# A change to a kernel

A Trainium2 kernel in Tile for eight cores. Each change is traced through the code before it is run; then its result is given, and at the end why.

## The inputs

From the reference program:

~~~python
D_MODEL = 2048
BATCH = 1
SEQ = 256
DEPTH = 1
MIX_WIDTH = D_MODEL
CONV_WIDTH = MIX_WIDTH // 2
CONV_GROUPS = 8
CONV_K = 3
ATTN_WIDTH = MIX_WIDTH - CONV_WIDTH
N_DIFF_HEADS = 8
DIFF_DK = ATTN_WIDTH // N_DIFF_HEADS // 2
DIFF_DV = 2 * DIFF_DK
FFN_DIM = 5632
Q_BLOCK = 128
EPS = 1e-6
IN_COLS = 3 * CONV_WIDTH + 3 * ATTN_WIDTH
kernel_name = "hybrid_conv_diffattn_macaron_block"
_drawn_inputs = setup_float32
def setup_float32(seed: int = 0) -> dict:
    key = jax.random.key(0)
    ks = jax.random.split(key, 20)
    f32 = jnp.float32
    def w(k, shape, fan_in):
        return jax.random.normal(k, shape, f32) * fan_in ** -0.5
    def gain(k, shape):
        return 1.0 + 0.05 * jax.random.normal(k, shape, f32)
    return {
        "x": jax.random.normal(ks[0], (BATCH, SEQ, D_MODEL), f32),
        "ffn1_norm": gain(ks[1], (DEPTH, D_MODEL)),
        "ffn1_w_gate": w(ks[2], (DEPTH, D_MODEL, FFN_DIM), D_MODEL),
        "ffn1_w_up": w(ks[3], (DEPTH, D_MODEL, FFN_DIM), D_MODEL),
        "ffn1_w_down": w(ks[4], (DEPTH, FFN_DIM, D_MODEL), FFN_DIM),
        "mix_norm": gain(ks[5], (DEPTH, D_MODEL)),
        "w_in": w(ks[6], (DEPTH, D_MODEL, IN_COLS), D_MODEL),
        "conv_w": w(ks[7], (DEPTH, CONV_K, CONV_WIDTH), CONV_K),
        "lambda_q1": 0.1 * jax.random.normal(ks[8], (DEPTH, DIFF_DK), f32),
        "lambda_k1": 0.1 * jax.random.normal(ks[9], (DEPTH, DIFF_DK), f32),
        "lambda_q2": 0.1 * jax.random.normal(ks[10], (DEPTH, DIFF_DK), f32),
        "lambda_k2": 0.1 * jax.random.normal(ks[11], (DEPTH, DIFF_DK), f32),
        "subln_w": gain(ks[12], (DEPTH, DIFF_DV)),
        "w_out": w(ks[13], (DEPTH, MIX_WIDTH, D_MODEL), MIX_WIDTH),
        "ffn2_norm": gain(ks[14], (DEPTH, D_MODEL)),
        "ffn2_w_gate": w(ks[15], (DEPTH, D_MODEL, FFN_DIM), D_MODEL),
        "ffn2_w_up": w(ks[16], (DEPTH, D_MODEL, FFN_DIM), D_MODEL),
        "ffn2_w_down": w(ks[17], (DEPTH, FFN_DIM, D_MODEL), FFN_DIM),
        "final_norm": gain(ks[18], (D_MODEL,)),
    }
def setup_float32(seed=0):
    import zlib
    import numpy as np
    out = dict(_drawn_inputs(seed))
    spreads = {}
    factors = {'lambda_k1': 8.0, 'lambda_q2': 8.0, 'subln_w': 2.925, 'ffn2_norm': 3.661}
    for name, (base, spread) in spreads.items():
        noise = np.random.default_rng([zlib.crc32(name.encode()), seed]).standard_normal(out[name].shape)
        drawn = base * np.exp(spread * noise) if base else spread * noise
        out[name] = __import__('jax').numpy.asarray(drawn.astype(out[name].dtype))
    for name, factor in factors.items():
        out[name] = (out[name] * factor).astype(out[name].dtype)
    return out
def setup_inputs():
    return {k: jnp.asarray(v).astype(jnp.bfloat16) for k, v in setup_float32(0).items()}
~~~

## The kernel

This version passes the check below. Parts that the changes do not touch are left out, as marked.

~~~python
import ml_dtypes
import numpy as np
from concourse import mybir
import concourse.bass as bass
ALL = [list(range(8))]
A8 = ("core_a", "core_b", "hbm")
F32 = mybir.dt.float32
BF = mybir.dt.bfloat16
I32 = mybir.dt.int32
ACTF = mybir.ActivationFunctionType
ALU = mybir.AluOpType
AX = mybir.AxisListType
ENG = mybir.EngineType
EPS = 1e-6
D = 2048
NK = 16
FF = 704
def input_shard_spec():
    return {
        "ffn1_w_gate": (None, None, A8),
        "ffn1_w_up": (None, None, A8),
        "ffn1_w_down": (None, A8, None),
        "w_in": (None, None, "core_a"),
        "w_out": (None, None, A8),
        "ffn2_w_gate": (None, None, A8),
        "ffn2_w_up": (None, None, A8),
        "ffn2_w_down": (None, None, A8),
    }
def _const_tables():
    t = np.zeros((128, 272), np.float32)
    t[:, 0:128] = np.eye(128)
    for p in range(128):
        t[p, 128 + p % 16] = 1.0
    q = np.arange(128)[:, None]
    k = np.arange(128)[None, :]
    t[:, 144:272] = np.where(k <= q, 0.0, -1e30)
    m = np.zeros((8, 128, 2), np.float32)
    m[:4, :, 0] = 1.0
    m[4:, :, 1] = 1.0
    return t.astype(ml_dtypes.bfloat16), m
class Event:
    def __init__(self):
        self.time = None
class Emitter:
    def __init__(self):
        self.t = 0.0
        self.c = 0.0
        self.eng = {}
        self.procs = []
        self.n = 0
    def spawn(self, gen, prio, at=None):
        self.n += 1
        self.procs.append([prio, self.n, self.t if at is None else at, gen])
    def prio(self, v):
        self.cur[0] = v
    def free(self, key):
        return max(0.0, self.c - self.t, self.eng[key] - self.t - 0.05)
    def left(self, more=0.0):
        return max(0.0, self.c + more - self.t)
    def run(self):
        while self.procs:
            def wake(p):
                if isinstance(p[2], Event):
                    return None if p[2].time is None else p[2].time
                return p[2]
            known = [(wake(p), p) for p in self.procs if wake(p) is not None]
            ready = [p for w, p in known if w <= self.t + 1e-9]
            if not ready:
                nxt = min(w for w, _ in known)
                self.idle(nxt - self.t)
                self.t = nxt
                continue
            p = min(ready, key=lambda p: (p[0], p[1]))
            self.c = self.t
            self.cur = p
            try:
                v = next(p[3])
            except StopIteration:
                self.procs.remove(p)
                continue
            p[2] = v if isinstance(v, Event) else self.t + v
class Timed:
    def __init__(self, em, eng, key, fixed, per):
        self.em, self.engine, self.key, self.fixed, self.per = em, eng, key, fixed, per
        em.eng[key] = 0.0
    def __getattr__(self, name):
        f = getattr(self.engine, name)
        def call(*a, **kw):
            r = f(*a, **kw)
            o = a[0] if a else kw["out"]
            if name == "tensor_reduce":
                o = a[1]
            n = 1
            for d in list(o.shape)[1:]:
                n *= int(d)
            em = self.em
            end = max(em.c + 0.12, em.eng[self.key]) + self.fixed + n * self.per
            em.eng[self.key] = em.c = end
            return r
        return call
HOP = 2.35
def kernel(tc, ins, outs):
    nc = tc.nc
    out = outs[0]
    em = Emitter()
    V = Timed(em, nc.vector, "V", 0.065, 1 / 960)
    S = Timed(em, nc.scalar, "S", 0.1, 1 / 1220)
    G, T = nc.gpsimd, nc.tensor
# ... lines 109 to 113 left out
    def sync_after(later, earlier):
        tc.add_manual_dep(later.ins, earlier.ins.name,
                          mybir.DependencyInfo(mybir.DependencyClass.Sync, mybir.DependencyReason.DATA),
                          reason="dma pacing")
# ... lines 118 to 124 left out
    ):
        def bank(h, name):
            print("PRED", name, round(em.t, 2))
            return pp.tile([128, 512], F32, tag=f"g{h}", name=name)
        def bank_bf(h, name):
            return pp.tile([128, 1024], BF, tag=f"g{h}", name=name)
        def obank(name):
            print("PRED", name, round(em.t, 2))
            return pp.tile([128, 512], F32, tag="o", name=name, bufs=1)
        def mm(o, lhsT, rhs, n, start, stop):
            T.matmul(o, lhsT=lhsT, rhs=rhs, start=start, stop=stop, skip_group_check=True)
            em.t += max(n, 50) / 1950.0
            em.c = em.t + 0.05
        def tr(o, in_, idn):
            T.transpose(o, in_, idn)
            em.t += 128 / 1950.0
            em.c = em.t + 0.05
        def hop():
            return em.left(HOP + (1.3 if clock[0] > em.c else 0.0))
        def until(t):
            return max(0.0, t - em.t)
        warm = cp.tile([128, 512], BF, name="warm")
        nc.vector.memset(warm[:], 0.0)
        tab = cp.tile([128, 272], BF, name="tab")
        vec1 = cp.tile([16, 128], BF, name="vec1")
# ... lines 150 to 152 left out
        ident = tab[:, 0:128]
        sel1 = tab[:, 128:144]
        cmask = tab[:, 144:272]
        big = [ap.tile([128, 6144], BF, name=f"big{h}") for h in range(2)]
        x_sb = [cp.tile([128, D], BF, name=f"x{h}") for h in range(2)]
# ... lines 158 to 161 left out
        fin_t = [ap.tile([128, 8, 129], F32, name=f"fin{h}") for h in range(2)]
# ... lines 163 to 168 left out
        arrive = {}
        clock = [1.6]
        gate = [None]
        def wload(out_ap, in_ap, nbytes, key=None, depth=3):
            d = nc.sync.dma_start(out=out_ap, in_=in_ap)
            if len(pace) >= depth + 8:
                sync_after(d, pace[-depth])
            if gate[0] is not None:
                sync_after(d, gate[0])
                gate[0] = None
            pace.append(d)
            clock[0] += nbytes / 330e3
            if key is not None:
                arrive[key] = clock[0] + 0.9
            return d
        def load_gu(f, first=False, depth=3, which=range(8)):
# ... lines 185 to 187 left out
            for i in which:
                w = wp.tile([128, 2, 2, FF], BF, tag=f"gu{i}", name=f"gu{i}_{f}")
                ks = [(0, 1), (1, 2)] if first and i == 0 else [(0, 2)]
                for lo, hi in ks:
                    n = 128 * (hi - lo) * FF * 2
                    wload(w[:, lo:hi, 0, :], wg[:, 2 * i + lo:2 * i + hi, :], n, None, depth)
                    wload(w[:, lo:hi, 1, :], wu[:, 2 * i + lo:2 * i + hi, :], n, (f, "gu", 2 * i + lo), depth)
                    arrive[(f, "gu", 2 * i + hi - 1)] = arrive[(f, "gu", 2 * i + lo)]
                tiles.append(w)
            return tiles
        clock[0] += 3.2
        gu1 = load_gu("ffn1", True)
        vecs = cp.tile([128, 128], BF, name="vecs")
# ... lines 201 to 208 left out
        selown = cp.tile([128, 16], BF, name="selown")
        nc.gpsimd.dma_start(out=selown[:], in_=tab_d[:, bass.ds(pid_g * 16, 16)])
        msk = cp.tile([128, 2], F32, name="msk")
        nc.gpsimd.dma_start(out=msk[:], in_=msk_d[bass.ds(pid_g, 1), :, :].rearrange("a p c -> (a p) c"))
        lamv = cp.tile([128, 4, 64], BF, name="lamv")
        for i, n in enumerate(["lambda_q1", "lambda_k1", "lambda_q2", "lambda_k2"]):
            nc.gpsimd.dma_start(out=lamv[:, i, :], in_=ins[n][:, :].to_broadcast([128, 64]))
        gfin = cp.tile([128, 256], BF, name="gfin")
        nc.gpsimd.dma_start(out=gfin[:],
                            in_=ins["final_norm"][bass.ds(pid_g * 256, 256)].unsqueeze(0).to_broadcast([128, 256]))
        wd1_t = wp.tile([128, 6, D], BF, tag="wd", name="wd1")
        wdv = ins["ffn1_w_down"][0]
        for k in range(6):
            n = 128 if k < 5 else 64
            wload(wd1_t[0:n, k, :], wdv[128 * k:128 * k + n, :], n * D * 2, ("wd1", k))
        win = wp.tile([128, 4, 4, 3, 256], BF, name="win")
        wi_v = ins["w_in"][0].rearrange("(kk k p) (j c) -> kk p k j c", p=128, k=4, j=3)
        off = nc.sync.snap((pid_s % 4) * 256)
        for j in range(3):
            for kk in range(4):
                wload(win[:, kk, :, j, :], wi_v[kk, :, :, j, bass.ds(off, 256)], 128 * 4 * 256 * 2, ("win", j))
        wo = wp.tile([128, 16, 256], BF, name="wo")
        wov = ins["w_out"][0].rearrange("(k p) c -> p k c", p=128)
        for i in range(2):
            wload(wo[:, 8 * i:8 * i + 8, :], wov[:, 8 * i:8 * i + 8, :], 128 * D * 2, ("wo", i))
        late = {}
        def load_wd2(part):
            if part == 0:
                late["wd"] = wp.tile([128, 8, 6, 256], BF, tag="wd", name="wd2")
            w = late["wd"]
            v = ins["ffn2_w_down"][0]
            for r in range(4 * part, 4 * part + 4):
                wload(w[:, r, 0:5, :], v[r * FF:r * FF + 640, :].rearrange("(c p) n -> p c n", p=128), 128 * 5 * 512, None, 2)
            if part == 1:
                wload(w[0:64, :, 5, :], v.rearrange("(r q) n -> q r n", q=FF)[640:704, :, :], 64 * 8 * 512, ("wd2", 0))
        ones_f = cp.tile([128, 128], F32, name="ones_f")
        nc.vector.memset(ones_f[:], 1.0)
        g1T = cp.tile([128, 16], F32, name="g1T")
        epsD = cp.tile([128, 1], F32, name="epsD")
        nc.vector.memset(epsD[:], EPS)
        gT = cp.tile([128, 32], F32, name="gT")
        sel25 = cp.tile([128, 16], BF, name="sel25")
        qz = [ap.tile([128, 2, 2, 128], BF, name=f"qz{h}") for h in range(2)]
        aT1 = [ap.tile([128, 6, 128], BF, tag=f"aT{h}", name=f"aT_{h}") for h in range(2)]
        for h in range(2):
            G.memset(qz[h][:], 0.0)
            G.memset(aT1[h][64:128, 5, :], 0.0)
        kT = ap.tile([128, 2, 256], BF, name="kT")
        u = ap.tile([128, 2, 258], BF, name="u")
        G.memset(u[:], 0.0)
        v_sb = [ap.tile([128, 2, 128], BF, name=f"v{h}") for h in range(2)]
        rB = {(n, h): ap.tile([128, 128], F32, name=f"rB_{n}{h}") for n in ("x", "f1", "mx") for h in range(2)}
        rc = {(n, h): ap.tile([128, 1], F32, name=f"rc_{n}{h}") for n in ("x", "mx") for h in range(2)}
        ssr = [ap.tile([8, 128], F32, name=f"ssr{h}") for h in range(2)]
        x2 = [ap.tile([128, 2, 128], F32, name=f"x2_{h}") for h in range(2)]
        xtok = [ap.tile([128, 256], F32, name=f"xtok{h}") for h in range(2)]
        xres = [ap.tile([128, 8, 2, 16], F32, name=f"xres{h}") for h in range(2)]
        wb = pp.tile([128, 512], F32, tag="w", name="warm_ps", bufs=1)
        def warmup(n):
            for i in range(n):
                T.matmul(wb[:, 0:256], lhsT=warm[:, 0:128], rhs=warm[:, 0:256], start=True, stop=True, skip_group_check=True)
        def idle(gap):
            n = int((gap * 0.75 - 0.15) / 0.131)
            if n > 0 and em.t > 5.0:
                warmup(n)
        em.idle = idle
        warmup(12)
        def load_g1():
            ps = bank_bf(1, "ps_vec1")
            T.transpose(ps[:, 0:16], vec1[:], ident[0:16, 0:16])
            V.tensor_copy(g1T[:], ps[:, 0:16])
        def rsqrt(dst, src, n, p, w, nm):
            xs = sp.tile([128, 16], F32, tag="nr_x", name=f"nrx_{nm}")[0:p, 0:w]
            t = sp.tile([128, 16], F32, tag="nr_t", name=f"nrt_{nm}")[0:p, 0:w]
            V.tensor_scalar(xs, src, 1.0 / n, EPS, op0=ALU.mult, op1=ALU.add)
            yield em.left()
            V.tensor_scalar(dst.bitcast(I32), xs.bitcast(I32), -0.5, float(0x5F3759DF), op0=ALU.mult, op1=ALU.add)
            yield em.left()
            for _ in range(2):
# ... lines 288 to 290 left out
                yield em.left()
                V.scalar_tensor_tensor(dst, t, 1.5, dst, op0=ALU.add, op1=ALU.mult)
                yield em.left()
        def rsqrt16(cols, n, nm):
            xs = [sp.tile([128, 1], F32, tag=f"nc_x{i}", name=f"ncx_{nm}{i}") for i in range(len(cols))]
            ws = [sp.tile([128, 1], F32, tag=f"nc_w{i}", name=f"ncw_{nm}{i}") for i in range(len(cols))]
            def step(f):
                c0 = em.c
                for (d, s_), x, w in zip(cols, xs, ws):
                    em.c = c0
                    f(d, s_, x[:], w[:])
                return em.left()
            yield step(lambda d, s_, x, w: V.tensor_scalar(x, s_, 1.0 / n, EPS, op0=ALU.mult, op1=ALU.add))
            yield step(lambda d, s_, x, w: V.tensor_scalar(d.bitcast(I32), x.bitcast(I32), -0.5, float(0x5F3759DF),
                                                           op0=ALU.mult, op1=ALU.add))
            for c in (-3.0, -12.0):
                yield step(lambda d, s_, x, w: V.tensor_scalar(w, x, d, d, op0=ALU.mult, op1=ALU.mult))
                yield step(lambda d, s_, x, w: V.scalar_tensor_tensor(d, w, c, d, op0=ALU.add, op1=ALU.mult))
        gmix = cp.tile([128, NK, 16], F32, name="gmix")
        lr = cp.tile([128, 8], F32, name="lr")
        nlam = cp.tile([128, 1], F32, name="nlam")
        subl = cp.tile([128, 1], F32, name="subl")
        cdiag = cp.tile([128, 3, 2, 128], BF, name="cdiag")
        identf = cp.tile([128, 128], F32, name="identf")
        def late_consts():
            ps = pp.tile([128, 1024], BF, tag="o", name="ps_vec", bufs=1)
            T.transpose(ps[:, 0:128], vecs[:], ident)
            V.tensor_copy(gT[:], ps[:, 0:32])
            V.tensor_copy(gmix[:], gT[:, 0:16].unsqueeze(2).to_broadcast([128, NK, 16]))
            lp = sp.tile([128, 2, 64], F32, name="lp", bufs=1)
# ... lines 321 to 333 left out
        def spread(n, h):
            dg = sp.tile([128, 128], F32, tag="dgf", name=f"dgf_{n}{h}")
            V.tensor_scalar(dg[:], ident, rc[(n, h)][:, 0:1], None, op0=ALU.mult)
            yield em.left(3.0 if n == "x" else 0.3)
            b = obank(f"sp_{n}{h}")
            mm(b[:, 0:128], ones_f[:], dg[:], 512, True, True)
            V.tensor_copy(rB[(n, h)][:], b[:, 0:128])
            rbev[(n, h)].time = em.c
        hT1 = {}
        ht_ready = {}
        def first_norm(h):
            x = x_sb[h]
            hT = sp.tile([128, NK, 128], BF, tag="part", bufs=3, name=f"hT1_{h}")
            hT1[h] = hT
            ss = sp.tile([128, 8], F32, tag="ss", name=f"ss{h}")
# ... lines 349 to 366 left out
            def stats():
                for q4 in range(4):
                    j1 = sp.tile([128, 256], F32, tag="sq", name=f"j1{h}{q4}")
                    S.activation(j1[:].bitcast(BF), x[:, 512 * q4:512 * q4 + 512], ACTF.Square, accum_out=ss[:, q4:q4 + 1])
                    yield em.free("S")
                V.tensor_reduce(ss[:, 4:5], ss[:, 0:4], axis=AX.X, op=ALU.add)
                yield from rsqrt16([(rc[("x", h)][:], ss[:, 4:5])], D, f"x{h}")
                V.tensor_scalar(rc[("x", h)][:], rc[("x", h)][:], 0.0625, None, op0=ALU.mult)
                yield from spread("x", h)
            em.spawn(stats(), -1, at=em.t + 2.0)
        def swiglu_evac(*a):
            ev = Event()
            em.spawn(swiglu_gen(ev, *a), 0, at=em.c)
            return ev
        def swiglu_gen(ev, g, u_, r, dst, p, w, nm):
# ... lines 382 to 385 left out
            def v3(a):
                return a if w == 128 else a.rearrange("p (c t) -> p c t", t=128)
            tm = sp.tile([128, w], F32, tag=f"tm{w}", name=f"tm_{nm}", bufs=3)[0:p, :]
            th = sp.tile([128, w], F32, tag=f"th{w}", name=f"th_{nm}", bufs=3)[0:p, :]
            V.tensor_tensor(v3(tm), v3(g), rb, op=ALU.mult)
            S.activation(th, tm, ACTF.Tanh, scale=0.5)
            yield em.free("V")
            V.scalar_tensor_tensor(tm, th, 1.0, tm, op0=ALU.add, op1=ALU.mult)
            yield em.free("V")
            V.tensor_tensor(dst, v3(tm), v3(u_), op=ALU.mult)
            ev.time = em.c
        def gate_up1(h):
            w, aT, f = gu1, aT1[h], "ffn1"
            while (h, 3) not in ht_ready:
                yield 0.05
            t = hT1[h]
            r_ = ("x", h)
            bs = [bank(h, f"{n}_f1{h}") for n in "gut"]
            evs = []
            def tiles(g, k):
                wk, r = w[k // 2][:, k % 2, :, :], t[:, k, :]
                if g < 2:
                    for gu_ in range(2):
                        for i in range(2):
                            c = 2 * g + i
                            mm(bs[g][:, gu_ * 256 + i * 128:gu_ * 256 + i * 128 + 128], wk[:, gu_, c * 128:c * 128 + 128], r,
                               128, k == 0 and gu_ == 0 and i == 0, k == NK - 1)
                else:
                    for i in range(2):
                        mm(bs[2][:, i * 128:i * 128 + 128], wk[:, i, 512:640], r, 128, k == 0 and i == 0, k == NK - 1)
            def tails(lo, hi):
                for k in range(lo, hi):
                    for i in range(2):
                        mm(bs[2][64 * i:64 * i + 64, 256:384], w[k // 2][:, k % 2, i, 640:704], t[:, k, :], 72,
                           False, k == NK - 1)
            def evac(g):
                b = bs[g]
                if g < 2:
                    evs.append(swiglu_evac(b[:, 0:256], b[:, 256:512], r_, aT[:, 2 * g:2 * g + 2, :], 128, 256, f"a{g}_f1{h}"))
                else:
                    evs.append(swiglu_evac(b[:, 0:128], b[:, 128:256], r_, aT[:, 4, :], 128, 128, f"b_f1{h}"))
                    evs.append(swiglu_evac(b[0:64, 256:384], b[64:128, 256:384], r_, aT[0:64, 5, :], 64, 128, f"c_f1{h}"))
            split = NK if h == 0 else 10
            for k in range(split):
                ta = max(arrive[(f, "gu", k)], ht_ready[(h, k // 4)] + 0.1)
                if ta > em.t:
                    yield ta - em.t
# ... lines 433 to 438 left out
            if h == 1:
                yield until(arrive[(f, "gu", 15)])
            for g in range(2):
                for k in range(split, NK):
# ... lines 443 to 446 left out
                tiles(2, k)
                if k % 2:
                    yield 0
            tails(8, NK)
            evac(2)
            for e in evs:
                yield e
        h2_sent = [Event(), Event()]
        def after(evs, f, *a):
            for e in (evs if isinstance(evs, tuple) else (evs,)) + (h2_sent[1],):
                yield e
            f(*a)
        def gate_up2(h, send):
            w, aT, f = late["gu"], aT1[h], "ffn2"
            t = hag2[h]
            r_ = ("mx", h)
            for g in range(2):
                b = bank(h, f"gu{g}_f2{h}")
                for k in range(NK):
                    ta = arrive[(f, "gu", k)]
                    if ta > em.t:
                        yield ta - em.t
                    wk, r = w[k // 2][:, k % 2, :, :], t[:, k // 2, (k % 2) * 128:(k % 2) * 128 + 128]
                    for gu_ in range(2):
                        for i in range(2):
                            c = 2 * g + i
                            mm(b[:, gu_ * 256 + i * 128:gu_ * 256 + i * 128 + 128], wk[:, gu_, c * 128:c * 128 + 128], r,
                               128, k == 0 and gu_ == 0 and i == 0, k == NK - 1)
                    yield 0
                ev = swiglu_evac(b[:, 0:256], b[:, 256:512], r_, aT[:, 2 * g:2 * g + 2, :], 128, 256, f"g{g}_f2{h}")
            em.spawn(after(ev, send, 0), 0)
            b = bank(h, f"gu2_f2{h}")
            for k in range(NK):
                wk, r = w[k // 2][:, k % 2, :, :], t[:, k // 2, (k % 2) * 128:(k % 2) * 128 + 128]
                for i in range(2):
                    mm(b[:, i * 128:i * 128 + 128], wk[:, i, 512:640], r, 128, k == 0 and i == 0, k == NK - 1)
                if k % 2:
                    yield 0
            ev1 = swiglu_evac(b[:, 0:128], b[:, 128:256], r_, aT[:, 4, :], 128, 128, f"b_f2{h}")
            b3 = bank(h, f"gu3_f2{h}")
            for k in range(NK):
                wk, r = w[k // 2][:, k % 2, :, :], t[:, k // 2, (k % 2) * 128:(k % 2) * 128 + 128]
                for i in range(2):
                    mm(b3[64 * i:64 * i + 64, 0:128], wk[:, i, 640:704], r, 64, k == 0, k == NK - 1)
            ev2 = swiglu_evac(b3[0:64, 0:128], b3[64:128, 0:128], r_, aT[0:64, 5, :], 64, 128, f"c_f2{h}")
            em.spawn(after((ev1, ev2), send, 1), 0)
            yield 0
        def down1(h, part):
            aT = aT1[h]
            r_ = rc[("x", h)][:, 0:1]
            def one(b, n, k):
                p = 64 if k == 5 else 128
                mm(b[:], aT[0:p, k, :], wd1_t[0:p, k, n * 512:n * 512 + 512], 512, k == 0, k == 5)
            def evac(b, n):
                sl = slice(n * 512, n * 512 + 512)
                if n % 2 == 0:
                    V.tensor_scalar(part[:, sl], b[:], r_, None, op0=ALU.mult)
                else:
                    S.activation(part[:, sl], b[:], ACTF.Copy, scale=r_)
            yield rbev[("x", h)]
            if h == 0:
                bs = [obank(f"o0_f1{h}")] + [bank(h, f"o{n}_f1{h}") for n in range(1, 4)]
                for k in range(4):
                    ta = arrive[("wd1", k)]
                    if ta > em.t:
                        yield ta - em.t
                    for n in range(4):
                        one(bs[n], n, k)
                        yield 0
                ta = arrive[("wd1", 5)]
                if ta > em.t:
                    yield ta - em.t
                for n in range(4):
# ... lines 520 to 523 left out
                    yield 0
            else:
                for n in range(4):
                    b = bank(h, f"o{n}_f1{h}")
                    for k in range(6):
                        one(b, n, k)
                        if k % 2 == 1 and k < 5:
                            yield 0
                    evac(b, n)
# ... lines 533 to 538 left out
        ) as cc:
            sems = list(cc.sems)
            def xchg(dst, src, **kw):
                s1 = sems.pop()
                inc = cc.remote_dma_broadcast_einops(dst, src, remote_sem=s1, **kw)
                cc.wait_inc(s1, inc, acquire=[dst])
            def f1_exchange(h):
# ... lines 546 to 551 left out
                for c in range(NK):
                    mm(b[:, c * 16:c * 16 + 16], xs[:, c * 128:c * 128 + 128], selown[:], 16, c == 0, False)
                em.c = late[("p_ready", h)]
                yield hop()
                for c in range(NK):
                    mm(b[:, c * 16:c * 16 + 16], r[:, c * 128:c * 128 + 128], sel25[:], 16, False, c == NK - 1)
                hh = sp.tile([128, 256], BF, tag="hh", name=f"hh_{nm}")
                V.tensor_tensor(hh[:], b[:, 0:256], gmix[:].rearrange("p c t -> p (c t)"), op=ALU.mult)
                xchg(hag1[h], hh[:], repeat="R p f -> S p R f")
                c0 = em.c
                sq = sp.tile([128, 256], F32, tag="sq", name=f"sq_{nm}")
                S.activation(sq[:], b[:, 0:256], ACTF.Square)
                c1 = em.c
                y = sp.tile([128, 256], F32, tag="y1", name=f"y_{nm}")
                S.copy(y[:], b[:, 0:256])
                em.c = c1
                rd = sp.tile([128, 16], F32, tag="rd", name=f"rd_{nm}")
                V.tensor_reduce(rd[:], sq[:].rearrange("p (c t) -> p t c", t=16), axis=AX.X, op=ALU.add)
                def stats():
                    yield 0
                    b2 = obank(f"st_{nm}")
                    mm(b2[:, 0:16], ones_f[:], rd[:], 100, True, True)
                    se = sp.tile([128, 16], F32, tag="se", name=f"se_{nm}")
                    yield from rsqrt(se[:], b2[:, 0:16], D, 128, 16, nm)
                    xchg(rB[("f1", h)][:].rearrange("p (r t) -> p r t", r=8), se[:], repeat="R p f -> S p R f")
                    if h == 0:
                        gate[0] = cc.last_trigger
                        clock[0] = max(clock[0], em.c)
                        late["gu"] += load_gu("ffn2", which=range(4))
                    xchg(xres[h][:].rearrange("p r i t -> p r (i t)"), y[:].rearrange("p (s f) -> p s f", s=8),
                         rearrange="R p S f -> S p R f")
                    rbev[("f1", h)].time = em.c + 1.4
                em.spawn(stats(), 0, at=em.c)
                em.c = c0
                yield hop()
            def attn_head(h, i, fin, ob, vr):
                q = qz[h]
                nk = 128 * (h + 1)
                sb = bank(h, f"sc{h}{i}")
                for c2 in range(2):
                    o = sb[:, c2 * 256:c2 * 256 + nk]
                    mm(o, q[:, i, c2, :], kT[:, i, 0:nk], nk, c2 == 0, False)
                    mm(sb[:, c2 * 256 + nk - 128:c2 * 256 + nk], ident, cmask, 128, False, c2 == 1)
                mx = sp.tile([128, 8], F32, tag=f"mx{i}", name=f"mx{h}{i}")
                pr_ = sp.tile([128, 2, 256], BF, tag=f"pr{i}", name=f"pr{h}{i}", bufs=1)
                dg = sp.tile([128, 2, 128], BF, tag=f"dg{i}", name=f"dg{h}{i}", bufs=1)
                V.tensor_reduce(mx[:, 0:2], sb[:].rearrange("p (c k) -> p c k", c=2)[:, :, 0:nk], axis=AX.X, op=ALU.max,
                                negate=True)
                yield em.free("S")
                for c2 in range(2):
                    S.activation(pr_[:, c2, 0:nk], sb[:, c2 * 256:c2 * 256 + nk], ACTF.Exp,
                                 bias=mx[:, c2:1 + c2], accum_out=mx[:, 4 + c2:5 + c2])
                yield em.free("V")
                V.reciprocal(mx[:, 6:8], mx[:, 4:6])
                V.tensor_scalar(dg[:, 0, :], ident, mx[:, 6:7], None, op0=ALU.mult)
                V.tensor_scalar(dg[:, 1, :], ident, mx[:, 7:8], nlam[:, 0:1], op0=ALU.mult, op1=ALU.mult)
                yield em.left()
                ab = bank(h, f"ab{h}{i}")
                for kb in range(h + 1):
                    for c2 in range(2):
                        mm(ab[:, kb * 128:kb * 128 + 128], pr_[:, c2, kb * 128:kb * 128 + 128], dg[:, c2, :], 128,
                           kb == 0 and c2 == 0, c2 == 1)
                aTb = sp.tile([128, 2, 128], BF, tag=f"aTb{i}", name=f"aTb{h}{i}", bufs=1)
                V.tensor_copy(aTb[:, 0:h + 1, :], ab[:, 0:nk].rearrange("p (b t) -> p b t", t=128))
                yield em.left()
                if vr.time is None or vr.time > em.t:
                    yield vr
                if not ob:
                    ob.append(bank(h, f"ob{h}"))
                for kb in range(h + 1):
                    mm(ob[0][:, i * 128:i * 128 + 128], aTb[:, kb, :], v_sb[kb][:, i, :], 128, len(ob) == 1 and kb == 0, kb == h)
                ob.append(None)
                fin.time = em.t
            def mixer(h):
                t = hag1[h]
                q = qz[h]
                r_ = rB[("f1", h)]
                pb = [bank(h, f"pj{i}{h}") for i in range(3)]
                P0 = sp.tile([128, 2, 128], F32, tag="P0", name=f"P0_{h}")
                vT = sp.tile([128, 2, 128], BF, tag="vT", name=f"vT_{h}")
                ob = []
                tk = slice(h * 128, h * 128 + 128)
                vr = Event()
                fins = [Event(), Event()]
                def tile_mm(j, i, o, st):
                    ta = arrive[("win", j)]
                    if ta > em.t:
                        yield ta - em.t
                    for k in range(NK):
                        mm(o, win[:, k // 4, k % 4, j, i * 128:i * 128 + 128], t[:, :, k * 16:k * 16 + 16], 128,
                           st and k == 0, k == NK - 1)
                        if k % 4 == 3:
                            yield 0
                for i in range(2):
                    for j in range(2):
                        yield from tile_mm(j, i, pb[i][:, j * 128:j * 128 + 128], j == 0)
                    src = pb[i][:, 0:128]
                    yield rbev[("f1", h)]
                    for c2 in range(2):
                        pr = slice(64 * c2, 64 * c2 + 64)
                        V.scalar_tensor_tensor(q[pr, i, c2, :], src[pr, :], 0.125, r_[pr, :], op0=ALU.mult, op1=ALU.mult)
                    V.tensor_tensor(kT[:, i, tk], pb[i][:, 128:256], r_[:], op=ALU.mult)
                    em.spawn(attn_head(h, i, fins[i], ob, vr), 0.5 + h, at=em.c)
                    V.tensor_tensor(P0[:, i, :], src, r_[:], op=ALU.mult)
                for i in range(2):
                    yield from tile_mm(2, i, pb[2][:, i * 128:i * 128 + 128], i == 0)
                V.tensor_tensor(vT[:], pb[2][:, 0:256].rearrange("p (i t) -> p i t", i=2),
                                r_[:].unsqueeze(1).to_broadcast([128, 2, 128]), op=ALU.mult)
                yield em.left()
                pv = bank_bf(h, f"pv{h}")
                for i in range(2):
                    tr(pv[:, i * 128:i * 128 + 128], vT[:, i, :], ident)
                S.copy(v_sb[h][:], pv[:, 0:256].rearrange("p (i t) -> p i t", i=2))
                V.tensor_tensor(u[:, :, 2 + h * 128:130 + h * 128], kT[:, :, tk], vT[:], op=ALU.mult)
                vr.time = em.c
                yield em.left()
                bc = bank(h, f"cv{h}")
                for i in range(2):
                    for k in range(3):
                        mm(bc[:, i * 128:i * 128 + 128], cdiag[:, k, i, :],
                           u[:, i, h * 128 + k:h * 128 + k + 128], 128, i == 0 and k == 0, k == 2)
                for i in range(2):
                    yield fins[i]
                os_ = sp.tile([128, 256], BF, tag="os", name=f"os{h}")
                jq = sp.tile([128, 256], F32, tag="sq", name=f"jq{h}")
                st = sp.tile([128, 8], F32, tag="st", name=f"st{h}")
                ob = ob[0]
                for i in range(2):
                    S.activation(jq[:, i * 128:i * 128 + 128], ob[:, i * 128:i * 128 + 128], ACTF.Square,
                                 accum_out=st[:, i:i + 1])
                c0 = em.c
                S.copy(os_[:], ob[:, 0:256])
                em.c = c0
                yc = sp.tile([128, 256], F32, tag="yc", name=f"yc_{h}")
                V.tensor_tensor(yc[:], P0[:].rearrange("p i t -> p (i t)"), bc[:, 0:256], op=ALU.mult)
                em.c = c0
                yield from rsqrt16([(st[:, 4 + i:5 + i], st[:, i:i + 1]) for i in range(2)], 128, f"at{h}")
                dr = sp.tile([128, 2, 128], BF, tag="dr", name=f"dr{h}")
                for i in range(2):
                    V.tensor_scalar(dr[:, i, :], ident, st[:, 4 + i:5 + i], 0.0625, op0=ALU.mult, op1=ALU.mult)
                yield em.left()
                bt = bank(h, f"bt{h}")
                for i in range(2):
                    mm(bt[:, i * 128:i * 128 + 128], os_[:, i * 128:i * 128 + 128], dr[:, i, :], 128, i == 0, True)
                yT = sp.tile([128, 256], BF, tag="yT", name=f"yT{h}")
                V.scalar_tensor_tensor(yT[:], bt[:, 0:256], subl[:, 0:1], yc[:], op0=ALU.mult, op1=ALU.add)
                xchg(yag[h], yT[:], repeat="R p f -> S p R f")
                if h == 0:
# ... lines 700 to 704 left out
                for k in range(NK):
                    for i in range(2):
                        mm(bx[:, i * 128:i * 128 + 128], wo[:, k, i * 128:i * 128 + 128],
                           yag[h][:, k // 2, (k % 2) * 128:(k % 2) * 128 + 128], 128, k == 0 and i == 0, k == NK - 1)
                    if k % 4 == 3:
                        yield 0
                V.tensor_tensor(x2[h][:].rearrange("p i (r t) -> p i r t", r=8),
                                bx[:, 0:256].rearrange("p (i r t) -> p i r t", i=2, r=8),
                                xres[h][:].rearrange("p r i t -> p i r t"), op=ALU.add)
                hh = sp.tile([128, 256], BF, tag="hh", name=f"hh_mx{h}")
                V.tensor_scalar(hh[:, 0:128], x2[h][:, 0, :], gT[:, 16:17], None, op0=ALU.mult)
                S.activation(hh[:, 128:256], x2[h][:, 1, :], ACTF.Copy, scale=gT[:, 17:18])
                c0 = em.c
                xchg(hag2[h], hh[:], repeat="R p f -> S p R f")
                gate[0] = cc.last_trigger
                clock[0] = max(clock[0], em.c)
                load_wd2(h)
                sq = sp.tile([128, 256], F32, tag="sq", name=f"sq_mx{h}")
                S.activation(sq[:], x2[h][:].rearrange("p i t -> p (i t)"), ACTF.Square)
                def stats():
                    b = obank(f"ssp{h}")
                    for i in range(2):
                        mm(b[0:1, 0:128], ones_f[:, 0:1], sq[:, i * 128:i * 128 + 128], 512, i == 0, i == 1)
                    row = sp.tile([1, 128], F32, tag="row", name=f"row{h}")
                    V.tensor_copy(row[:], b[0:1, 0:128])
                    xchg(ssr[h][:], row[:], repeat="R t f -> S (R t) f")
                    yield hop()
                    b = obank(f"ssc{h}")
                    mm(b[:, 0:1], ssr[h][:], ones_f[0:8, 0:1], 64, True, True)
                    yield from rsqrt16([(rc[("mx", h)][:], b[:, 0:1])], D, f"mx{h}")
                    V.tensor_scalar(rc[("mx", h)][:], rc[("mx", h)][:], 0.0625, None, op0=ALU.mult)
                    yield from spread("mx", h)
                    yield 1.0
                    b = obank(f"xt{h}")
                    for i in range(2):
                        T.transpose(b[:, i * 128:i * 128 + 128], x2[h][:, i, :], identf[:])
                    S.copy(xtok[h][:], b[:, 0:256])
                    V.tensor_scalar(rc[("mx", h)][:], rc[("mx", h)][:], 0.25, None, op0=ALU.mult)
                    rbev[("tok", h)].time = em.c
                em.spawn(stats(), 0, at=em.c)
                em.c = c0
                yield hop()
            gu1_done = [Event(), Event()]
            dn1_done = [Event(), Event()]
            gu2_done = [Event(), Event()]
            def half(h):
                em.spawn(first_norm(h), h, at=3.5 + 2.2 * h)
                yield 3.6 + 2.2 * h
                yield from gate_up1(h)
                gu1_done[h].time = em.t
                if h == 1:
                    late["gu"] = []
                part = sp.tile([128, D], BF, tag="part", bufs=3, name=f"part_f1{h}")
                late[("part", h)] = part
                yield from down1(h, part)
                em.prio(-1)
                yield from f1_exchange(h)
                em.prio(1 + h)
                yield from mixer(h)
                def send(piece):
                    c = slice(0, 4) if piece == 0 else slice(4, 6)
                    dst = aag[h][:, :, 0:512] if piece == 0 else aag[h][:, :, 512:768]
                    xchg(dst, aT1[h][:, c, :].rearrange("p c t -> p (c t)"), repeat="R p f -> S p R f")
                h2_sent[h].time = em.t
                em.prio(5 + h)
                yield from gate_up2(h, send)
                gu2_done[h].time = em.t
                if h == 0:
                    yield gu2_done[1]
                yield max(0.0, arrive[("wd2", 0)] - em.t)
                if h == 1:
                    nc.scalar.preload_act_table(ACTF.Sqrt)
                w = late["wd"]
                bd = [bank(h, f"dn{h}{q}") for q in range(2)]
                x3 = sp.tile([128, 256], F32, tag="y1", name=f"x3_{h}")
                msg = sp.tile([128, 129], F32, tag="msg", name=f"msg{h}")
                jq = sp.tile([128, 256], F32, tag="sq", name=f"jf{h}")
                rf = sp.tile([128, 8], F32, tag="rf", name=f"rf{h}")
                f = fin_t[h]
                for q in range(2):
                    cs = slice(128 * q, 128 * q + 128)
                    for c in range(6):
                        p = 64 if c == 5 else 128
                        for r in range(8):
                            mm(bd[q][:, 0:128], aag[h][0:p, r, c * 128:c * 128 + 128], w[0:p, r, c, cs], 128,
                               c == 0 and r == 0, c == 5 and r == 7)
                            if r % 4 == 3:
                                yield 0
                    yield rbev[("tok", h)]
                    V.scalar_tensor_tensor(x3[:, cs], bd[q][:, 0:128], rc[("mx", h)][:, 0:1], xtok[h][:, cs],
                                           op0=ALU.mult, op1=ALU.add)
                    c0 = em.c
                    S.activation(jq[:, cs], x3[:, cs], ACTF.Square, accum_out=rf[:, q:q + 1] if q == 0 else msg[:, 128:129])
                    em.c = c0
                    V.tensor_tensor(msg[:, 64 * q:64 * q + 64].bitcast(BF), x3[:, cs], gfin[:, cs], op=ALU.mult)
                    if q == 0:
                        xchg(f[:, :, 0:64], msg[:, 0:64], repeat="R p f -> S p R f")
                V.tensor_tensor(msg[:, 128:129], msg[:, 128:129], rf[:, 0:1], op=ALU.add)
                xchg(f[:, :, 64:129], msg[:, 64:129], repeat="R p f -> S p R f")
                yield hop()
                V.tensor_reduce(rf[:, 1:2], f[:, :, 128:129].rearrange("p r f -> p (r f)"), axis=AX.X, op=ALU.add)
                S.activation(rf[:, 2:3], rf[:, 1:2], ACTF.Sqrt, scale=1.0 / D, bias=epsD[:, 0:1])
                V.reciprocal(rf[:, 3:4], rf[:, 2:3])
                fo = sp.tile([128, 8, 256], BF, tag="part", bufs=3, name=f"fo{h}")
                orow = out[0, h * 128:h * 128 + 128, :]
                for q in range(2):
                    V.tensor_scalar(fo[:, 4 * q:4 * q + 3, :], hag2[h][:, 4 * q:4 * q + 3, :], rf[:, 3:4], None, op0=ALU.mult)
                    S.activation(fo[:, 4 * q + 3, :], hag2[h][:, 4 * q + 3, :], ACTF.Copy, scale=rf[:, 3:4])
                    nc.sync.dma_start(out=orow[:, 1024 * q:1024 * q + 1024],
                                      in_=fo[:, 4 * q:4 * q + 4, :].rearrange("p r f -> p (r f)"))
            def consts():
                yield 20.0
                late_consts()
# ... lines 818 to 822 left out
~~~

## The check

Each version is built for the chip and then run in the instruction-level simulator with its race detector on. The run must end, and the outputs must be finite and agree with the reference within bounds. A version can fail by a data race, a semaphore race, a deadlock, NaN or inf, wrong values, a read of memory that it has not written, or a refusal by the build. The simulator fills memory that was never written with NaN and refuses most reads of bytes that still belong to an earlier tile. Tile gives a tile its slot at its first write; tiles of one tag take their slots in the order in which the code first writes them, while other ready work may be reordered; a deadlock over slots is found when the kernel is built. The race detector takes semaphore waits and drains, with what follows from them, as order. Queue order serves between TensorE's matmuls and transposes, except in the row-tile case below; on another engine it does not order a compute instruction's write after an earlier compute instruction's read, whatever the distance. It also counts as data races, when nothing orders them, two engines on one PSUM bank and 32-partition quadrant, reads included; two matmuls from different row tiles of one tiling mode into one bank and quadrant; and two Pool instructions in which different Q7 cores both read or both write the same 16 partitions, the cores being counted from each operand's start partition. A wait on an engine's compute instruction covers its earlier compute instructions. Most reads of SBUF or PSUM bytes last written under another tensor's name are refused, padding included.

## Change 1, to the kernel above

~~~diff
--- before.py
+++ after.py
@@ -238,7 +238,7 @@
             w = late["wd"]
             v = ins["ffn2_w_down"][0]
             for r in range(4 * part, 4 * part + 4):
-                wload(w[:, r, 0:5, :], v[r * FF:r * FF + 640, :].rearrange("(c p) n -> p c n", p=128), 128 * 5 * 512, None, 2)
+                wload(w[:, r, 0:5, :], v[r * FF:r * FF + 640, :].rearrange("(c p) n -> p c n", p=128), 128 * 5 * 512)
             if part == 1:
                 wload(w[0:64, :, 5, :], v.rearrange("(r q) n -> q r n", q=FF)[640:704, :, :], 64 * 8 * 512, ("wd2", 0))
         ones_f = cp.tile([128, 128], F32, name="ones_f")
@@ -248,10 +248,9 @@
         nc.vector.memset(epsD[:], EPS)
         gT = cp.tile([128, 32], F32, name="gT")
         sel25 = cp.tile([128, 16], BF, name="sel25")
-        qz = [ap.tile([128, 2, 2, 128], BF, name=f"qz{h}") for h in range(2)]
+        qz = [ap.tile([128, 2, 128], BF, name=f"qz{h}") for h in range(2)]
         aT1 = [ap.tile([128, 6, 128], BF, tag=f"aT{h}", name=f"aT_{h}") for h in range(2)]
         for h in range(2):
-            G.memset(qz[h][:], 0.0)
             G.memset(aT1[h][64:128, 5, :], 0.0)
         kT = ap.tile([128, 2, 256], BF, name="kT")
         u = ap.tile([128, 2, 258], BF, name="u")
@@ -453,7 +452,7 @@
                 yield e
         h2_sent = [Event(), Event()]
         def after(evs, f, *a):
-            for e in (evs if isinstance(evs, tuple) else (evs,)) + (h2_sent[1],):
+            for e in (evs if isinstance(evs, tuple) else (evs,)):
                 yield e
             f(*a)
         def gate_up2(h, send):
@@ -499,7 +498,7 @@
                 mm(b[:], aT[0:p, k, :], wd1_t[0:p, k, n * 512:n * 512 + 512], 512, k == 0, k == 5)
             def evac(b, n):
                 sl = slice(n * 512, n * 512 + 512)
-                if n % 2 == 0:
+                if n % 2 == 0 and h == 0:
                     V.tensor_scalar(part[:, sl], b[:], r_, None, op0=ALU.mult)
                 else:
                     S.activation(part[:, sl], b[:], ACTF.Copy, scale=r_)
@@ -590,7 +589,8 @@
                 sb = bank(h, f"sc{h}{i}")
                 for c2 in range(2):
                     o = sb[:, c2 * 256:c2 * 256 + nk]
-                    mm(o, q[:, i, c2, :], kT[:, i, 0:nk], nk, c2 == 0, False)
+                    pr = slice(64 * c2, 64 * c2 + 64)
+                    mm(o, q[pr, i, :], kT[pr, i, 0:nk], nk, c2 == 0, False)
                     mm(sb[:, c2 * 256 + nk - 128:c2 * 256 + nk], ident, cmask, 128, False, c2 == 1)
                 mx = sp.tile([128, 8], F32, tag=f"mx{i}", name=f"mx{h}{i}")
                 pr_ = sp.tile([128, 2, 256], BF, tag=f"pr{i}", name=f"pr{h}{i}", bufs=1)
@@ -603,7 +603,9 @@
                                  bias=mx[:, c2:1 + c2], accum_out=mx[:, 4 + c2:5 + c2])
                 yield em.free("V")
                 V.reciprocal(mx[:, 6:8], mx[:, 4:6])
-                V.tensor_scalar(dg[:, 0, :], ident, mx[:, 6:7], None, op0=ALU.mult)
+                c0 = em.c
+                S.activation(dg[:, 0, :], ident, ACTF.Copy, scale=mx[:, 6:7])
+                em.c = c0
                 V.tensor_scalar(dg[:, 1, :], ident, mx[:, 7:8], nlam[:, 0:1], op0=ALU.mult, op1=ALU.mult)
                 yield em.left()
                 ab = bank(h, f"ab{h}{i}")
@@ -627,7 +629,6 @@
                 q = qz[h]
                 r_ = rB[("f1", h)]
                 pb = [bank(h, f"pj{i}{h}") for i in range(3)]
-                P0 = sp.tile([128, 2, 128], F32, tag="P0", name=f"P0_{h}")
                 vT = sp.tile([128, 2, 128], BF, tag="vT", name=f"vT_{h}")
                 ob = []
                 tk = slice(h * 128, h * 128 + 128)
@@ -645,14 +646,10 @@
                 for i in range(2):
                     for j in range(2):
                         yield from tile_mm(j, i, pb[i][:, j * 128:j * 128 + 128], j == 0)
-                    src = pb[i][:, 0:128]
                     yield rbev[("f1", h)]
-                    for c2 in range(2):
-                        pr = slice(64 * c2, 64 * c2 + 64)
-                        V.scalar_tensor_tensor(q[pr, i, c2, :], src[pr, :], 0.125, r_[pr, :], op0=ALU.mult, op1=ALU.mult)
+                    V.scalar_tensor_tensor(q[:, i, :], pb[i][:, 0:128], 0.125, r_[:], op0=ALU.mult, op1=ALU.mult)
                     V.tensor_tensor(kT[:, i, tk], pb[i][:, 128:256], r_[:], op=ALU.mult)
                     em.spawn(attn_head(h, i, fins[i], ob, vr), 0.5 + h, at=em.c)
-                    V.tensor_tensor(P0[:, i, :], src, r_[:], op=ALU.mult)
                 for i in range(2):
                     yield from tile_mm(2, i, pb[2][:, i * 128:i * 128 + 128], i == 0)
                 V.tensor_tensor(vT[:], pb[2][:, 0:256].rearrange("p (i t) -> p i t", i=2),
@@ -662,7 +659,7 @@
                 for i in range(2):
                     tr(pv[:, i * 128:i * 128 + 128], vT[:, i, :], ident)
                 S.copy(v_sb[h][:], pv[:, 0:256].rearrange("p (i t) -> p i t", i=2))
-                V.tensor_tensor(u[:, :, 2 + h * 128:130 + h * 128], kT[:, :, tk], vT[:], op=ALU.mult)
+                G.tensor_tensor(u[:, :, 2 + h * 128:130 + h * 128], kT[:, :, tk], vT[:], op=ALU.mult)
                 vr.time = em.c
                 yield em.left()
                 bc = bank(h, f"cv{h}")
@@ -683,7 +680,7 @@
                 S.copy(os_[:], ob[:, 0:256])
                 em.c = c0
                 yc = sp.tile([128, 256], F32, tag="yc", name=f"yc_{h}")
-                V.tensor_tensor(yc[:], P0[:].rearrange("p i t -> p (i t)"), bc[:, 0:256], op=ALU.mult)
+                V.scalar_tensor_tensor(yc[:], q[:].rearrange("p i t -> p (i t)"), 8.0, bc[:, 0:256], op0=ALU.mult, op1=ALU.mult)
                 em.c = c0
                 yield from rsqrt16([(st[:, 4 + i:5 + i], st[:, i:i + 1]) for i in range(2)], 128, f"at{h}")
                 dr = sp.tile([128, 2, 128], BF, tag="dr", name=f"dr{h}")
@@ -718,7 +715,9 @@
                 xchg(hag2[h], hh[:], repeat="R p f -> S p R f")
                 gate[0] = cc.last_trigger
                 clock[0] = max(clock[0], em.c)
-                load_wd2(h)
+                if h == 0:
+                    load_wd2(0)
+                    load_wd2(1)
                 sq = sp.tile([128, 256], F32, tag="sq", name=f"sq_mx{h}")
                 S.activation(sq[:], x2[h][:].rearrange("p i t -> p (i t)"), ACTF.Square)
                 def stats():
@@ -765,12 +764,16 @@
                     c = slice(0, 4) if piece == 0 else slice(4, 6)
                     dst = aag[h][:, :, 0:512] if piece == 0 else aag[h][:, :, 512:768]
                     xchg(dst, aT1[h][:, c, :].rearrange("p c t -> p (c t)"), repeat="R p f -> S p R f")
+                    a_sent[piece].time = em.t + HOP + (2.0 if piece == 0 else 0.8)
+                a_sent = [Event(), Event()]
                 h2_sent[h].time = em.t
                 em.prio(5 + h)
                 yield from gate_up2(h, send)
                 gu2_done[h].time = em.t
-                if h == 0:
-                    yield gu2_done[1]
+                em.prio(7 + h)
+                yield a_sent[0]
+                while ("wd2", 0) not in arrive:
+                    yield 0.5
                 yield max(0.0, arrive[("wd2", 0)] - em.t)
                 if h == 1:
                     nc.scalar.preload_act_table(ACTF.Sqrt)
@@ -785,6 +788,8 @@
                     cs = slice(128 * q, 128 * q + 128)
                     for c in range(6):
                         p = 64 if c == 5 else 128
+                        if c == 4:
+                            yield a_sent[1]
                         for r in range(8):
                             mm(bd[q][:, 0:128], aag[h][0:p, r, c * 128:c * 128 + 128], w[0:p, r, c, cs], 128,
                                c == 0 and r == 0, c == 5 and r == 7)
~~~

### Trace

1. Hunks in order.
 - `load_wd2`: pacing depth 2 becomes the default 3.
 - `qz`: `[128,2,2,128]` becomes `[128,2,128]`; its Pool memset goes.
 - `after`: no longer waits for `h2_sent[1]`.
 - `down1`'s `evac`: for h=1 every evacuation is on ScalarE.
 - Scores: two K=64 matmuls on partitions 0-63 and 64-127, into bank `sb`.
 - `dg[:,0,:]`: written by ScalarE.
 - Mixer: `P0` (tag P0) goes; one write of `q[:, i, :]`.
 - `u`: product moves to Pool.
 - `yc`: reads `q` times 8.0.
 - Both `load_wd2` parts are issued at h=0.
 - `a_sent` events replace `gu2_done[1]`; half 0's down projection may come earlier.

2. Pacing. `sync_after(d, pace[-depth])` now names the third DMA back. Each load writes its own `w[:, r, 0:5, :]`, r=0..7, and the last writes `w[0:64, :, 5, :]`; these regions are disjoint. Data readers rest on Tile's dependency on the tile, not on pacing. Closed.

3. Who writes `qz` without the memset? For i=0 and i=1, `V.scalar_tensor_tensor(q[:, i, :], pb[i][:, 0:128], 0.125, r_[:], ...)` covers 128 partitions by 128 columns. The head is spawned after that line and after `kT[:, i, tk]`. `yc` reads `q[:]` only after both `yield fins[i]`. For h=1, `kT[pr, i, 0:256]` includes columns 0..127, which mixer(0) writes, as before the change. No unwritten byte appears. The instruction has one PSUM input and one SBUF tensor, which is legal on VectorE.

4. Are the scores the same? Formerly the zeroed half of `q[:, i, c2, :]` removed the other 64 rows. Now `q[pr, i, :]` with `kT[pr, i, 0:nk]` contracts only rows 64*c2..64*c2+63. Output is [128, nk]. Start partitions 0 and 64 are legal row positions, and both operands agree. `start` is true only for c2=0, clearing the bank's bits; c2=1 finds columns 256.. clear and overwrites. Its mask then adds. Values agree.

5. Do the two row tiles collide? Both write bank `sb`, all four quadrants: c2=0 columns 0..nk-1, c2=1 columns 256..255+nk. The Trainium skill's PSUM page says different row tiles must not access one bank at once, so an adjacent pair would be a race. The sequence for each h and i is:
 - score on rows 0-63;
 - `mm(sb[:, c2 * 256 + nk - 128:...], ident, cmask, ...)` on rows 0-127;
 - score on rows 64-127;
 - full-row mask.

 The two tiles of the 64-row mode are therefore separated by a full-array matmul, which uses rows of both and belongs to another mode. Queue order serves from the first score to the mask and from the mask to the second score, so the pair is ordered through it.

6. Could scheduling remove the mask from between? The mask overlaps the first score's columns, so it follows it. The second score touches other columns but the same bank of the same tile, and same-bank TensorE pairs keep queue order under Tile; code order also gives the mask the earlier place, and `ident` and `cmask` are long ready. For h=1, i=1 the positions are the same with nk=256. Across heads, `sc{h}{i}` are separate tiles, and two live tiles never share a bank; a slot reused later follows VectorE and ScalarE reads through semaphores. The suspicion closes, though it rests on the intervening mask counting as order.

7. `S.activation(dg[:, 0, :], ident, ACTF.Copy, scale=mx[:, 6:7])`: SBUF operands and a [128,1] pointer scale, legal. `mx[:, 6:8]` comes from VectorE's reciprocal, so Tile inserts a wait. The two halves of `dg` are disjoint; the matmul waits for both writers. `evac` at h=1 likewise uses the existing ScalarE form, reading `b` in PSUM into disjoint `sl` of `part`.

8. Pool product: `u`, `kT` and `vT` are all SBUF, start at partition 0 and hold 128 rows. The earlier `G.memset(u[:], 0.0)` has the same core mapping, so between these two instructions no different core writes those partitions. Columns 2..129 for h=0 and 130..257 for h=1 are inside 258. The convolution reads `u[:, i, h*128+k : h*128+k+128]`, ending at 130 and 258. Its wait now goes to Pool's completion, which Tile generates. `vr.time = em.c` models time and releases the heads that `yield vr`.

9. `yc`: 8.0 times 0.125 restores the projection times `r_`; both factors are exact powers of two, so only bf16 rounding of `q` is new, and `kT` and `vT` are bf16 already. `q[:]` rearranged is [128,256], matching `bc[:, 0:256]`. One PSUM input. No large error follows.

10. `load_wd2(0)` then `load_wd2(1)` at h=0: part 0 creates `late["wd"]` with tag wd; part 1 reuses it. The slot wait on `wd1_t` was already there for part 0. Part 1's DMAs queue behind it on sync, and nothing `down1(1)` needs is loaded after them in the printed lines. `gate[0]` set at h=1 stays unused. `arrive[("wd2", 0)]` is set, and `while ("wd2", 0) not in arrive` guards half 1 arriving early.

11. Emission order of `aag`. `send(0)` sets `a_sent[0]` after its `xchg`; columns 0:512 are read for c=0..3 after `yield a_sent[0]`. `send(1)` sets `a_sent[1]`; c=4 and 5 (512:768) follow `yield a_sent[1]`, which passes at once for q=1. `a_sent` is bound before the `after` process calls `send`. No read is emitted before its exchange.

12. Can a remote `aag[0]` or `fin` write now land early? The definitions of `hag1`, `hag2`, `yag` and `aag` are left out, so their placement is not known. Causally, a core sends `aag[0]` after reading every core's `hag2[0]`, and each core sends that after its `wo` matmuls read `yag[0]`. A core sends `fin` for half 0 after c=5 of every r, which each core sent after its own gate_up2(0) reads of `hag2[0]`. So same-half sharing is ordered without `h2_sent[1]`. A cross-half overlap is shown by no printed line; names are indexed by h.

13. Slots and deadlock. Half 0's tail may interleave with half 1: `dn0*` banks use tag g0, used by half 0 only; `x3_0` follows both `y` tiles of tag y1; `jf0` waits for `rbev[("tok", 0)]`, which needs banks of tag o, each obtained and read in turn. `fo0` needs a part slot whose older users are finished by then. Among these tiles, likely no holder waits for a later tile of its tag. Exchanges pop distinct semaphores in the same order on all cores, each after what it needs, so no cycle shows. An earlier Sqrt only affects table loads.

14. Weighing: no fault is certain. The riskiest new access is the second 64-row score into `sb`, closed by the full-row mask `mm(sb[:, c2 * 256 + nk - 128:c2 * 256 + nk], ident, cmask, 128, False, c2 == 1)` between the two row tiles. Next is half 0's earlier exchange over hidden buffer placement. The forecast is a pass, with a data race as the main remaining risk.

Verdict before the run: it passes the check (chance of passing: 66 in 100).

### Result

The version failed with a data race.

~~~text
concourse.bass_interp.WorkerRaceCondition: Worker process crashed during simulation: 2 (exit code 1), 3 (exit code 1), 6 (exit code 1)
Worker 2 raised bass_rust.PsumBankConflict: PSUM bank conflict (core 1): PE WRITE(sc00_1011) and the earlier PE WRITE(sc00_1011) both use PSUM bank 3, partitions 0-31, and nothing orders them: the earlier instruction is PE instruction #1105 and engine PE is only synchronized with PE instructions through #1075. PSUM collision: two Tensor Engine matmuls from different row tiles (stationary operands at SBUF partitions 0 and 64, tiling mode 64x128) write the same PSUM bank quadrant (partitions 0-127 and 0-127) without ordering. The PE array runs different row tiles of one tiling mode concurrently; [cut]
Prior Instruction I-1012 :  PE Matmult wait:S[Activation_88]>=37 out=[dt.float32@sc00_1011_set:[[512, 128], [1, 128]]] in=[dt.bfloat16@kT_212_set:[[512, 64], [1, 128]], dt.bfloat16@qz0_206_set:[[256, 64], [1, 128]]] start_tensor_calc=True stop_tensor_calc=False tile_size=(64, 128) tile_position=(0, 0) ldweights=False  layer=timed_kernel
Current Instruction I-1014 :  PE Matmult out=[dt.float32@sc00_1011_set+256:[[512, 128], [1, 128]]] in=[dt.bfloat16@kT_212_set+32768:[[512, 64], [1, 128]], dt.bfloat16@qz0_206_set+16384:[[256, 64], [1, 128]]] start_tensor_calc=False stop_tensor_calc=False tile_size=(64, 128) tile_position=(64, 0) ldweights=False  layer=timed_kernel
Prior Instruction Traceback:
File "kernel.py", line 826, in kernel
em.run()
File "kernel.py", line 77, in run
v = next(p[3])
File "kernel.py", line 593, in attn_head
mm(o, q[pr, i, :], kT[pr, i, 0:nk], nk, c2 == 0, False)
File "kernel.py", line 135, in mm
T.matmul(o, lhsT=lhsT, rhs=rhs, start=st
~~~

## Trying a fix

Step 5 raised this pair and closed it wrongly: a full-row mask between two row tiles is not a wait. The message names two matmuls on sc00, stationary operands at partitions 0 and 64, both in 64x128 mode, in PSUM bank 3. The prior one, I-1012, is the c2=0 score at offset 0; the current one, I-1014, is the c2=1 score at offset 256. PE is synchronized only through #1075, before #1105. The line mm(o, q[pr, i, :], kT[pr, i, 0:nk], ...) with pr = slice(64 * c2, 64 * c2 + 64) set it off; all four heads share it. A repair needs a wait or different banks. One bank per c2 keeps the K=64 scores and the compact q. Each score then starts its own group, and the maximum is taken per bank.

~~~diff
--- before.py
+++ after.py
@@ -587,18 +587,18 @@
                 q = qz[h]
                 nk = 128 * (h + 1)
-                sb = bank(h, f"sc{h}{i}")
+                sb = [bank(h, f"sc{h}{i}{c2}") for c2 in range(2)]
                 for c2 in range(2):
-                    o = sb[:, c2 * 256:c2 * 256 + nk]
+                    o = sb[c2][:, 0:nk]
                     pr = slice(64 * c2, 64 * c2 + 64)
-                    mm(o, q[pr, i, :], kT[pr, i, 0:nk], nk, c2 == 0, False)
-                    mm(sb[:, c2 * 256 + nk - 128:c2 * 256 + nk], ident, cmask, 128, False, c2 == 1)
+                    mm(o, q[pr, i, :], kT[pr, i, 0:nk], nk, True, False)
+                    mm(sb[c2][:, nk - 128:nk], ident, cmask, 128, False, True)
                 mx = sp.tile([128, 8], F32, tag=f"mx{i}", name=f"mx{h}{i}")
                 pr_ = sp.tile([128, 2, 256], BF, tag=f"pr{i}", name=f"pr{h}{i}", bufs=1)
                 dg = sp.tile([128, 2, 128], BF, tag=f"dg{i}", name=f"dg{h}{i}", bufs=1)
-                V.tensor_reduce(mx[:, 0:2], sb[:].rearrange("p (c k) -> p c k", c=2)[:, :, 0:nk], axis=AX.X, op=ALU.max,
-                                negate=True)
+                for c2 in range(2):
+                    V.tensor_reduce(mx[:, c2:c2 + 1], sb[c2][:, 0:nk], axis=AX.X, op=ALU.max, negate=True)
                 yield em.free("S")
                 for c2 in range(2):
-                    S.activation(pr_[:, c2, 0:nk], sb[:, c2 * 256:c2 * 256 + nk], ACTF.Exp,
+                    S.activation(pr_[:, c2, 0:nk], sb[c2][:, 0:nk], ACTF.Exp,
                                  bias=mx[:, c2:1 + c2], accum_out=mx[:, 4 + c2:5 + c2])
                 yield em.free("V")
~~~

Two live tiles never share a bank, so the two row tiles no longer meet. Each head now holds two slots of tag g0 or g1, likely three per tag. The second waits for pj0 or ab, whose last readers are already emitted, and the score banks are released by the Exp reads, so no slot cycle shows. The remaining risk is a fault of half 0's earlier exchanges that the first failure hid. A pass is more likely than not. Chance of passing: 71 in 100.

The patched version passed the check.

The pass confirms that one bank for each `c2` removes the reported conflict, and that the Pool product and the earlier sends hid no second fault; no run tested those hunks alone. The patched version was not run on a chip. It is a cure that keeps the 64-row scores and the compact `q`, at the cost of a second bank per head. "A repair needs a wait or different banks" is too narrow: full-row operands, as in the original kernel, also remove the row tiles. "likely three per tag", and the slot argument with it, rests on a left-out line.

## Why change 1 failed

The rule is in the check's text: TensorE queue order does not serve in the row-tile case, and two matmuls from different row tiles of one tiling mode may not write one PSUM bank and quadrant unordered. Tile adds nothing here: it leaves two TensorE accesses to one bank to queue order. Disjoint columns do not help, as the unit is bank and quadrant.

Before the change, the full-row `q[:, i, c2, :]` against `kT[:, i, 0:nk]` made no row tiles in `sb`; the memset and the half-writes kept the other 64 rows zero.

The Trainium skill's PSUM page gives error 1004 as measured for such pairs at four or more columns. Whether a full-array matmul between them prevents overlap on a chip was not run, so the harm there is unclear.

The trace in hindsight. Step 5 found the right pair, bank and rule, then closed it with "so the pair is ordered through it", assuming that the mask passes order from one row tile to the other. No rule cited says so. The check grants queue order except in the row-tile case and takes semaphore waits and drains as order; neither stands between the scores.

Step 6 was right that "same-bank TensorE pairs keep queue order under Tile", but that is only the order of issue, which does not serve between different row tiles of one tiling mode in one bank and quadrant. Its conclusion "The suspicion closes" was false, although it admitted that the closure rested on the mask counting as order. Step 14 then named that mask as the closing line. The slice `pr`, the shared `sb` and the absence of any wait between the four `mm` calls showed the fault beforehand.

Step 10's "`gate[0]` set at h=1 stays unused" was not provable either, since a later load could sit in lines left out. The patched version changes only the score banks and passes, so the risk that step 14 ranked next, half 0's earlier exchange, did not show as a fault.

To carry over. When a matmul is cut into partition slices such as 0-63 and 64-127, check whether the pieces write one PSUM bank and quadrant. If they do, require a semaphore wait or a drain between them, or separate PSUM tiles, or go back to full-row operands; do not let a full-array matmul in between stand for order.
